# A change to a kernel

A Trainium2 kernel in raw Bass. Each change is traced through the code before it is run; then its result is given, and at the end why.

## The inputs

From the reference program:

~~~python
D_MODEL = 2048
BATCH = 1
SEQ = 256
DEPTH = 1
CHUNK = 64
D_MIX = D_MODEL
NORM_EPS = 1e-6
DSA_WIDTH = D_MIX // 2
DSA_HEAD_DIM = 128
DSA_HEADS = DSA_WIDTH // DSA_HEAD_DIM
IDX_HEADS = 16
IDX_DIM = 64
TOPK_MAX = 256
ROPE_THETA = 10000.0
RWKV_WIDTH = D_MIX - DSA_WIDTH
RWKV_HEAD_DIM = 64
RWKV_HEADS = RWKV_WIDTH // RWKV_HEAD_DIM
DECAY_LORA = 64
AICL_LORA = 64
GATE_LORA = 160
GN_EPS = 64e-5
N_GROUPS = 4
EXPERTS_PER_GROUP = 4
N_EXPERTS = N_GROUPS * EXPERTS_PER_GROUP
TOP_K_IN_GROUP = 2
D_EXPERT = 512
DSA_SPLITS = (DSA_WIDTH, DSA_WIDTH, DSA_WIDTH, IDX_HEADS * IDX_DIM, IDX_DIM, IDX_HEADS)
RWKV_SPLITS = (RWKV_WIDTH, DECAY_LORA, RWKV_WIDTH, RWKV_WIDTH, AICL_LORA, GATE_LORA)
DSA_COLS = sum(DSA_SPLITS)
RWKV_COLS = sum(RWKV_SPLITS)
IN_COLS = DSA_COLS + RWKV_COLS
A_HEADS = 8
A_EXPAND = 128
A_HEAD_V = 128
A_WIDTH = A_HEADS * A_EXPAND
A_CHUNK = 16
B_GROUPS = ((128, 1), (512, 4), (2048, 16))
B_HEADS_PER_GROUP = 4
B_HEAD_DIM = 64
C_WIDTH = 768
def setup_inputs(seed=0):
    out = dict(first_inputs(seed))
    for name, value in second_inputs(seed + 1).items():
        if name != "x":
            out[name + "_2"] = value
    return out
def setup_inputs(seed=0):
    import zlib
    import numpy as np
    out = dict(_drawn_inputs(seed))
    spreads = {}
    factors = {'q_gain': 7.277,
     'k_gain': 8.0,
     'k_k': 22.336,
     'k_a': 3.0,
     'ln_x_w': 6.824,
     'ln_x_b': 26.91,
     'b_route_group': 8.0,
     'b_route_expert': 29.315,
     'rel_bias_2': 49.662,
     'mix_norm_pre_2': 5.194,
     'mix_norm_post_2': 86.251,
     'b_gate_2': 37.926,
     'hgrn_norm_w_2': 53.989,
     'conv_b_2': 64.0,
     'conv_ln_g_2': 200.0,
     'conv_ln_b_2': 200.0,
     'mlp_norm_pre_2': 21.656,
     'mlp_norm_post_2': 88.651,
     'g_ffn': 4.797}
    for name, (base, spread) in spreads.items():
        noise = np.random.default_rng([zlib.crc32(name.encode()), seed]).standard_normal(out[name].shape)
        drawn = base * np.exp(spread * noise) if base else spread * noise
        out[name] = __import__('jax').numpy.asarray(drawn.astype(out[name].dtype))
    for name, factor in factors.items():
        out[name] = (out[name] * factor).astype(out[name].dtype)
    return out
~~~

## The kernel

This version passes the check below. Parts that the changes do not touch are left out, as marked.

~~~python
from contextlib import ExitStack
import numpy as np
import concourse.bass as bass
from concourse import mybir
F32 = mybir.dt.float32
F32R = mybir.dt.float32r
U32 = mybir.dt.uint32
ALU = mybir.AluOpType
ACT = mybir.ActivationFunctionType
AX = mybir.AxisListType
P = 128
D = 2048
S = 256
T = S // P
KT = D // P
# ... lines 16 to 18 left out
NB = 512
HD, NH = 128, 8
IH, ID = 16, 64
# ... lines 22 to 24 left out
QCH = 64
# ... lines 26 to 30 left out
NG, EPG = 4, 4
NE = NG * EPG
FE = 512
SLICES = 16
GH, GK = 8, 128
GW = GH * GK
BH, BD = 12, 64
# ... lines 38 to 117 left out
class Ring:
# ... lines 119 to 123 left out
    def load(self, sp, slot, src, k, cols=NB):
# ... lines 125 to 132 left out
    def rest(self, sp, src, iters, body, slots=RING):
        per, base = body // slots, [n - 1 for n in self.loads]
        if iters > 1:
            with sp.Fori(0, iters - 1) as i:
                for j in range(slots, body + slots):
                    ap = src(i, j) if j < body else src(i + 1, j - body)
                    self.load(sp, j % slots, ap, i * per + (base[j % slots] + j // slots + 1), ap.shape[-1])
        for j in range(slots, body):
            ap = src(iters - 1, j)
            self.load(sp, j % slots, ap, base[j % slots] + (iters - 1) * per + j // slots + 1, ap.shape[-1])
        for n in range(slots):
            self.loads[n] = base[n] + iters * per
# ... lines 145 to 149 left out
class Split:
    HALF = KC // 2
    def __init__(self, stage, ring, act, body, ready=None, slots=RING):
        self.ring, self.act, self.body, self.nc = ring, act, body, stage.chip.nc
        self.ready, self.slots = ready is not None, slots
        self.w = [stage.sb(f"w_{n}", [P, 4, self.HALF, NB], F32R) for n in ("hi", "lo")]
        self.a = ready if self.ready else [stage.sb(f"a_{n}", [P, KT, S], F32R) for n in ("hi", "lo")]
        self.hi_done, self.lo_done, self.half_used, self.act_hi, self.act_lo = (
            stage.sem(n) for n in ("hi_done", "lo_done", "half_used", "act_hi", "act_lo"))
    def parts(self, k, t):
        tt = slice(t * P, (t + 1) * P)
        return self.a[0][:, k, tt], self.a[1][:, k, tt]
    def begin_scalar(self, sc, cols=lambda j: NB):
        for q in range(4):
            ks = slice(q * KC, (q + 1) * KC)
# ... lines 165 to 167 left out
    def begin_vector(self, ve, cols=lambda j: NB):
        for q in range(4):
            ks = slice(q * KC, (q + 1) * KC)
# ... lines 171 to 173 left out
            if q < 2:
                self.lo(ve, q, 0, cols(q))
    def begin_tensor(self, pe):
        pe.sem_inc(self.half_used, 2)
    def chunks(self, make, engine, i, first, last, cols=lambda j: NB):
        for j in range(first, last):
# ... lines 180 to 188 left out
    def hi_half(self, sc, j, half, i, cols=NB):
# ... lines 190 to 195 left out
        ks = slice(half * self.HALF, (half + 1) * self.HALF)
        self.nc.scalar.copy(self.w[0][:, self._half(j, half), :, 0:cols],
                            ring.buf[:, slot, ks, 0:cols]).then_inc(self.hi_done, 1)
    def hi(self, sc, j, i, cols=NB):
        for half in range(2):
            self.hi_half(sc, j, half, i, cols)
    def lo_half(self, ve, j, half, i, cols=NB):
        ve.wait_ge(self.hi_done, self._halves(j, half, i))
        ks, q = slice(half * self.HALF, (half + 1) * self.HALF), self._half(j, half)
        self.nc.vector.tensor_tensor(self.w[1][:, q, :, 0:cols], self.ring.buf[:, j % self.slots, ks, 0:cols],
                                     self.w[0][:, q, :, 0:cols].bitcast(F32), ALU.subtract).then_inc(self.lo_done, 1)
    def lo(self, ve, j, i, cols=NB):
        for half in range(2):
            self.lo_half(ve, j, half, i, cols)
    def use_half(self, pe, j, half, i, out, parts, k0, first, last, cols=NB, tiles=T):
# ... lines 211 to 213 left out
        for k in range(self.HALF):
            kk = half * self.HALF + k
            w_hi, w_lo = (w[:, self._half(j, half), k, 0:cols] for w in self.w)
            for t in range(tiles):
                a_hi, a_lo = parts(k0 + kk, t)
                passes = [(a_hi, w_hi), (a_hi, w_lo)] + ([] if a_lo is None else [(a_lo, w_hi)])
                for n, (a, w) in enumerate(passes):
                    mm = self.nc.tensor.matmul(out(t), a, w, start=(first and k == n == 0),
                                               stop=(last and k == self.HALF - 1 and n == len(passes) - 1))
        mm.then_inc(self.half_used if half == 0 else self.ring.free[j % self.slots], 1)
    def use(self, pe, j, i, out, parts, k0, first, last, cols=NB, tiles=T):
        for half in range(2):
            self.use_half(pe, j, half, i, out, parts, k0, first and half == 0, last and half == 1, cols, tiles)
# ... lines 227 to 243 left out
class Chip:
    def __init__(self, nc, ctx, dram):
# ... lines 246 to 248 left out
        self.ring = Ring(nc, lambda n: ctx.enter_context(nc.semaphore(n)),
                         ctx.enter_context(nc.sbuf_tensor("ring", [P, RING, KC, NB], F32)))
        self.cols = ctx.enter_context(nc.sbuf_tensor("cols", [P, P], F32))
    def c(self, name):
        at, n = COL[name]
        return self.const[:, at:at + n]
class Stage:
# ... lines 256 to 259 left out
    def __exit__(self, *error):
        if error[0] is None:
# ... lines 262 to 265 left out
    def sb(self, name, shape, dt=F32):
        return self.ctx.enter_context(self.chip.nc.sbuf_tensor(f"{self.name}_{name}", shape, dt))
# ... lines 268 to 316 left out
def normed(chip, name, x, out, gain, shift=None):
    nc = chip.nc
    with Stage(chip, name) as st:
# ... lines 320 to 324 left out
        with nc.Block() as block:
            @block.scalar
            def _(sc):
# ... lines 328 to 330 left out
                for g in range(0, groups, 2):
                    sc.wait_ge(turned, g + 1)
                    for k in (2 * g, 2 * g + 1):
                        ins = nc.scalar.activation(out[:, k], chip.psum[:, g % 4, k % 2 * S:(k % 2 + 1) * S],
                                                   ACT.Identity, scale=gain[:, k:k + 1],
                                                   bias=0.0 if shift is None else shift[:, k:k + 1])
                    ins.then_inc(left, 1)
            @block.vector
            def _(ve):
# ... lines 340 to 345 left out
                for g in range(1, groups, 2):
                    ve.wait_ge(turned, g + 1)
                    for k in (2 * g, 2 * g + 1):
                        ins = nc.vector.tensor_scalar(out[:, k], chip.psum[:, g % 4, k % 2 * S:(k % 2 + 1) * S],
                                                      gain[:, k:k + 1], 0.0 if shift is None else shift[:, k:k + 1],
# ... lines 351 to 363 left out
def project(chip, name, act, weights, width, dst, first_row, next_weights):
# ... lines 365 to 367 left out
    cols = lambda j: width
    rows = dst[first_row:first_row + S].rearrange("(t p) (b n) -> b p t n", p=P, n=width)
    with Stage(chip, name) as st:
# ... lines 371 to 374 left out
        with nc.Block() as block:
# ... lines 376 to 412 left out
            def _(ve):
# ... lines 414 to 420 left out
                with ve.Fori(0, iters - 1) as i:
                    for b in range(per):
                        split.chunks(split.lo, ve, i, b * KC + 2, (b + 1) * KC + 2, cols)
                        copy(b, i)
                for b in range(per):
                    split.chunks(split.lo, ve, iters - 1, b * KC + 2, min((b + 1) * KC + 2, body), cols)
                    copy(b, iters - 1)
        ring.used(iters, body)
class Modulation:
# ... lines 430 to 434 left out
        at = CC["c_2"][0]
        self.c = lambda k: chip.cols[:, at + k:at + k + 1].broadcast_to([P, 32])
        self.bank = lambda part: chip.psum[:, 6 if part == 1 else 7]
# ... lines 438 to 464 left out
    def leave(self, sc):
        part, nc = self.left, self.chip.nc
        last = part * KT + KT - 1
        sc.wait_ge(self.chip.ring.free[last % RING], self.uses + (last - self.start) // RING + 2)
# ... lines 469 to 475 left out
def sparse_attention(chip, mixT, ada):
# ... lines 477 to 481 left out
    with Stage(chip, "dsa") as st:
# ... lines 483 to 598 left out
        with ExitStack() as inner:
# ... lines 600 to 608 left out
            scored, relued, added, dve, lg, masked, expd, normd, pt, pt_left, ov, ov_left = (
                st.sem(n) for n in ("scored", "relued", "added", "dve2", "logits", "masked", "expd", "normd",
# ... lines 611 to 614 left out
            with nc.Block() as block:
# ... lines 616 to 619 left out
                def _(pe):
                    n = 0
                    for t in range(T):
                        for h2 in range(IH // 2):
                            if n >= 2:
                                pe.wait_ge(relued, n - 1)
                            for j in range(2):
                                lo = j * ID
                                mm = nc.tensor.matmul(bank[:, 2 * (n % 2) + j, 0:keys(t)],
                                                      qiT[lo:lo + ID, h2, t * P:(t + 1) * P],
                                                      kiT[lo:lo + ID, 0:keys(t)], start=True, stop=True)
# ... lines 631 to 670 left out
                def _(sc):
                    n = 0
                    for t in range(T):
                        for h2 in range(IH // 2):
                            sc.wait_ge(scored, n + 1)
                            if n >= 2:
                                sc.wait_ge(added, n - 1)
# ... lines 678 to 707 left out
                def _(ve):
# ... lines 709 to 711 left out
                    for t in range(T):
                        for h2 in range(IH // 2):
                            ve.wait_ge(relued, n + 1)
                            for j in range(2):
# ... lines 716 to 721 left out
                                else:
                                    nc.vector.scalar_tensor_tensor(a, x, w[:, t, h:h + 1], a, ALU.mult,
                                                                   ALU.add).then_inc(added, 1)
                                    ve.wait_ge(added, n + 1)
                            n += 1
                        for c in range(2):
                            lo, adm = c * QCH, (2 * t + c + 1) * QCH
                            step(nc.vector.tensor_copy(work[lo:lo + QCH, t, 0:adm], acc[lo:lo + QCH, t, 0:adm]))
# ... lines 730 to 756 left out
def rwkv(chip, mixT, ada, next_weights):
    nc, d, bank = chip.nc, chip.dram, chip.psum
# ... lines 759 to 766 left out
    half = lambda i: slice(H * i, H * i + H)
    heads = lambda a: a.rearrange("p t (h c) -> p t h c", h=RH)
    with Stage(chip, "rw") as st:
# ... lines 770 to 802 left out
        head = lambda q, hp: slice((2 * q + hp) * RN, (2 * q + hp + 1) * RN)
# ... lines 804 to 813 left out
        at = lambda r0, a, n: d["proj1"][r0:r0 + S, DSA_COLS + a:DSA_COLS + a + n].rearrange("(t p) n -> p t n", p=P)
        mu_of = lambda a, n: row(d["rwkv_shift_mix"][:, a:a + n])
        with nc.Block() as block:
# ... lines 817 to 854 left out
            def _(ve):
# ... lines 856 to 910 left out
                for f in range(8):
                    t, qs = f // 4, slice(f // 2 % 2 * 4, f // 2 % 2 * 4 + 4)
# ... lines 913 to 1007 left out
            def _(pe):
# ... lines 1009 to 1034 left out
                for t in range(T):
                    tt = slice(t * P, (t + 1) * P)
# ... lines 1037 to 1040 left out
                    for b in range(2):
                        n = slice(b * 512, (b + 1) * 512)
# ... lines 1043 to 1071 left out
                for f in range(8):
# ... lines 1073 to 1075 left out
                    for q in range(4 * qh, 4 * qh + 4):
                        for cp in range(2):
                            ts = slice((2 * t + cp) * H, (2 * t + cp + 1) * H)
# ... lines 1079 to 1083 left out
                for t in range(T):
                    pe.wait_ge(masked, 5 + t)
                    for q in range(Q):
                        for cp in range(2):
                            ts = slice((2 * t + cp) * H, (2 * t + cp + 1) * H)
# ... lines 1089 to 1105 left out
                def make_y(i):
# ... lines 1107 to 1111 left out
                    for q in range(Q):
                        x, nt = slot(X, 0, g, q), slot(NT, 0, g, q)
                        for cp in range(2):
                            o = slice(q * H, (q + 1) * H)
# ... lines 1116 to 1166 left out
                for c in range(2 * T):
                    t, cp = divmod(c, 2)
                    s_bank, y_bank = (4, 5, 0, None)[c], 6 - 4 * t
                    if s_bank is not None:
# ... lines 1171 to 1193 left out
                    if s_bank is not None:
# ... lines 1195 to 1250 left out
def square_product(chip, st, act, weights, next_weights, load, begin, leave):
    ring, bank = chip.ring, chip.psum
# ... lines 1253 to 1255 left out
    pair = lambda b: slice((b % 2) * T, (b % 2) * T + T)
    with chip.nc.Block() as block:
        @block.sync
        def _(sp):
            load(sp)
            ring.rest(sp, weights, 1, body)
            if next_weights is not None:
# ... lines 1263 to 1277 left out
        def _(ve):
            split.begin_vector(ve)
            begin(ve)
            for b in range(D // NB):
                split.chunks(split.lo, ve, 0, b * KC + 2, min(b * KC + KC + 2, body))
                ring.done(ve, b * KC + KC - 1, 0, body)
                leave(slice(b * NB, (b + 1) * NB), bank[:, pair(b)]).then_inc(left, 1)
    ring.used(1, body)
def mix_output(chip, mixT, x1, weights, next_weights):
    nc, d = chip.nc, chip.dram
    with Stage(chip, "wout") as st:
        x_in = st.sem("x_in")
        def load_x(sp):
            sp.dma_start(x1[:], d["x"][0].rearrange("(t p) n -> p t n", p=P)).then_inc(x_in, 16)
        square_product(chip, st, mixT, weights, next_weights, load_x, lambda ve: ve.wait_ge(x_in, 16),
                       lambda n, pair: nc.vector.tensor_tensor(x1[:, :, n], x1[:, :, n], pair, ALU.add))
# ... lines 1294 to 1296 left out
    nc, bank = chip.nc, chip.psum
# ... lines 1298 to 1343 left out
class Routing:
    def __init__(self, ctx, nc):
        sb = lambda n, s, dt=F32: ctx.enter_context(nc.sbuf_tensor(f"rt_{n}", s, dt))
        self.parts = [sb(f"a_{n}", [P, KT, S], F32R) for n in ("hi", "lo")]
        self.slot_parts = [sb(f"s_{n}", [P, KT, SLOTS], F32R) for n in ("hi", "lo")]
        self.order = sb("order", [P, NG], mybir.dt.int32)
        self.share, self.slot_share = sb("share", [P, T, EPG]), sb("slot_share", [P, NG, EPG])
def route(chip, y, rt, back, gain, ada):
    nc, d, bank = chip.nc, chip.dram, chip.psum
    N = NG + NE
    with Stage(chip, "route") as st:
        w, b = st.sb("w", [P, KT, N]), st.sb("b", [P, N])
        w_parts = [st.sb(f"w_{n}", [P, KT, N], F32R) for n in ("hi", "lo")]
# ... lines 1357 to 1364 left out
        size, rank, of = st.sb("size", [P, NG]), st.sb("rank", [P, NG]), st.sb("of", [P, NG, NG])
# ... lines 1366 to 1374 left out
        block_of = lambda r: slice(AT[r], AT[r] + CAP[r])
        spare = (5, 6, 7, 0)
        gather = lambda k: bank[:, spare[k % 4], 0:SLOTS]
        with nc.Block() as block:
# ... lines 1379 to 1442 left out
            def _(ve):
# ... lines 1444 to 1477 left out
                step(nc.vector.tensor_scalar(rank[:], size[:], size[:, 0:1], 1.0, ALU.is_lt, ALU.add))
                for o in range(1, NG):
                    step(nc.vector.scalar_tensor_tensor(rank[:], size[:], size[:, o:o + 1], rank[:], ALU.is_lt, ALU.add))
                step(nc.vector.tensor_tensor(of[:], over(rank[:], 1, NG), over(slot[:, 0:NG], 2, NG), ALU.is_equal))
# ... lines 1482 to 1484 left out
                step(nc.vector.tensor_tensor(where[:], pick[:], over(rank[:], 1, T), ALU.mult))
                step(nc.vector.tensor_reduce(mine[:], where[:], AX.X, ALU.add))
                step(nc.vector.tensor_tensor(where[:], pick[:], ahead[:], ALU.mult))
                step(nc.vector.tensor_reduce(place[:], where[:], AX.X, ALU.add))
                step(nc.vector.tensor_scalar(place[:], place[:], 1.0, None, ALU.add))
                for r in range(NG):
                    step(nc.vector.scalar_tensor_tensor(where[:, :, r], mine[:], r + 1.0, place[:], ALU.is_equal, ALU.mult))
                for t in range(T):
                    for r in range(1, NG):
                        step(nc.vector.tensor_scalar(slots[:, t, block_of(r)], slot[:, 0:CAP[r]], where[:, t, r:r + 1],
                                                     None, ALU.is_equal))
                ve.sem_inc(slotted, 1)
                ve.wait_ge(exps, 2)
                step(nc.vector.tensor_reduce(gsum[:], gp[:], AX.X, ALU.add))
                step(nc.vector.reciprocal(gsum[:], gsum[:]))
                step(nc.vector.memset(big[:], -1.0))
                step(nc.vector.tensor_copy(big[:, :, 0:EPG], ep[:]))
                for t in range(T):
                    step(nc.vector.max(top[:, t], big[:, t]))
                    step(nc.vector.memset(key[:], GONE))
                    step(nc.vector.tensor_copy(key[:, 0:2], top[:, t, 0:2]))
                    step(nc.vector.match_replace(kept[:, t], key[:], big[:, t], 3e38))
                step(nc.vector.tensor_scalar(sel[:], kept[:, :, 0:EPG], 1e38, None, ALU.is_gt))
                step(nc.vector.tensor_tensor(ep[:], ep[:], sel[:], ALU.mult))
                step(nc.vector.tensor_reduce(share[:], ep[:], AX.X, ALU.add))
                step(nc.vector.reciprocal(share[:], share[:]))
                step(nc.vector.tensor_tensor(share[:], share[:], gsum[:], ALU.mult))
                step(nc.vector.tensor_tensor(ep[:], ep[:], over(share[:], 2, EPG), ALU.mult))
                ve.sem_inc(weighed, 1)
                step(nc.vector.tensor_scalar(mine[:], mine[:], 1.0, None, ALU.is_equal))
                step(nc.vector.tensor_tensor(rt.share[:], ep[:], over(mine[:], 2, EPG), ALU.mult))
                for k in range(KT):
                    ve.wait_ge(hi_made, k + 1)
                    nc.vector.scalar_tensor_tensor(rt.slot_parts[1][:, k], gather(k), gain[:, k:k + 1],
                                                   rt.slot_parts[0][:, k].bitcast(F32), ALU.mult,
                                                   ALU.subtract).then_inc(lo_made, 1)
                ve.wait_ge(backs, 2)
                for r in range(1, NG):
                    n, at = CAP[r], (r - 1) * S
                    step(nc.vector.tensor_copy(back[0:n, r - 1], bank[0:n, 3 + at // 512, at % 512:at % 512 + S]))
                    step(nc.vector.tensor_copy(rt.slot_share[0:n, r], bank[0:n, 1, r * EPG:(r + 1) * EPG]))
ROUNDS = ((1, 0), (1, 1), (1, 2), (0, 0), (1, 3), (2, 0), (2, 1), (0, 1),
          (2, 2), (2, 3), (3, 0), (0, 2), (3, 1), (3, 2), (3, 3), (0, 3))
def experts(chip, x1, rt, back, he, sums, source, next_weights):
    nc, ring, bank = chip.nc, chip.ring, chip.psum
    n_up, one = 8, 12
    last = len(ROUNDS) - 1
    body = len(ROUNDS) * one
    base = lambda s: n_up + s * one
    rank = lambda s: ROUNDS[s][0]
    tiles = lambda s: T if rank(s) == 0 else 1
    rows = lambda s: P if rank(s) == 0 else CAP[rank(s)]
    low = lambda s, b: (4 if b % 2 == 0 else 6) if rank(s) == 0 else 4 + b
    ends = lambda s: rank(s) > 0 and ROUNDS[s][1] == EPG - 1
    with Stage(chip, "moe") as st:
        split = Split(st, ring, None, body, ready=rt.parts)
        heT = [st.sb(f"heT_{n}", [P, KC, S], F32R) for n in ("hi", "lo")]
        act_done, he_done, turned, heT_hi, heT_lo, added, placed, returned = (
            st.sem(n) for n in ("act_done", "he_done", "turned", "heT_hi", "heT_lo", "added", "placed", "returned"))
        def parts(s):
            if rank(s) == 0:
                return split.parts
            at = slice(AT[rank(s)], AT[rank(s)] + rows(s))
            return lambda k, t: (rt.slot_parts[0][:, k, at], rt.slot_parts[1][:, k, at])
        he_parts = lambda s: lambda k, t: tuple(x[:, k, t * P:t * P + rows(s)] for x in heT)
        flat = lambda k: bank[:, 4 + k].rearrange("p (k s) -> p k s", k=2)
        one_tile = bank[:, 4].rearrange("p (k s) -> p k s", k=KC)
        with nc.Block() as block:
            @block.sync
            def _(sp):
                group = [sp.value_load(rt.order[0:1, r:r + 1], min_val=0, max_val=NG - 1) for r in range(NG)]
                def chunk(i, j):
                    s, q = divmod(j - n_up, one)
                    if s < 0:
                        s, q = 0, j
                    elif s < last and q < n_up:
                        s = s + 1
                    else:
                        q = q if s == last else q - n_up
                        return source(2, group[rank(s)] * EPG + ROUNDS[s][1], q)
                    return source(q // KC, group[rank(s)] * EPG + ROUNDS[s][1], q % KC)
                ring.first(sp, chunk)
                ring.rest(sp, chunk, 1, body)
# ... lines 1568 to 1578 stand in the diff
                            pe.wait_ge(added, 4 * s)
                        if b > 1 and rank(s) == 0:
# ... lines 1581 to 1586 stand in the diff
                    for k in range(KC):
                        for t in range(tiles(s)):
                            at = (k % 2 * T + t if rank(s) == 0 else k) * P
# ... lines 1590 to 1618 stand in the diff
                def f(s, j):
                    n = rows(s)
                    ring.done(sc, j, 0, body)
                    nc.scalar.activation(he[0:n, 0:tiles(s)], bank[0:n, 0:tiles(s)], ACT.Silu).then_inc(act_done, 1)
                def turned_hi(s):
                    sc.wait_ge(turned, s + 1)
                    if rank(s) == 0:
                        for k in range(2):
                            ins = nc.scalar.copy(heT[0][:, 2 * k:2 * k + 2], flat(k))
                    else:
                        ins = nc.scalar.copy(heT[0][:, :, 0:rows(s)], one_tile[:, :, 0:rows(s)])
                    ins.then_inc(heT_hi, 1)
                hi(0, 0, 6)
                f(0, 3)
                hi(0, 6, n_up + 2)
                for s in range(last):
                    turned_hi(s)
                    hi(base(s), 2, 6)
                    f(s + 1, base(s) + 3)
                    hi(base(s), 6, one + 2)
                turned_hi(last)
                hi(base(last), 2, KC)
            @block.vector
            def _(ve):
                lo = lambda j0, first, end: split.chunks(split.lo, ve, 0, j0 + first, j0 + end)
                def f(s):
                    r, e, n = *ROUNDS[s], rows(s)
                    ve.wait_ge(act_done, s + 1)
                    for t in range(tiles(s)):
                        share = rt.share[:, t, e:e + 1] if r == 0 else rt.slot_share[0:n, r, e:e + 1]
                        ins = nc.vector.scalar_tensor_tensor(he[0:n, t], he[0:n, t], share, bank[0:n, 2 + t],
                                                             ALU.mult, ALU.mult)
                    ins.then_inc(he_done, 1)
                def turned_lo(s):
                    ve.wait_ge(heT_hi, s + 1)
                    if rank(s) == 0:
                        for k in range(2):
                            ks = slice(2 * k, 2 * k + 2)
                            ins = nc.vector.tensor_tensor(heT[1][:, ks], flat(k), heT[0][:, ks].bitcast(F32), ALU.subtract)
                    else:
                        n = rows(s)
                        ins = nc.vector.tensor_tensor(heT[1][:, :, 0:n], one_tile[:, :, 0:n],
                                                      heT[0][:, :, 0:n].bitcast(F32), ALU.subtract)
                    ins.then_inc(heT_lo, 1)
                def add(s, b, j):
                    n, cols = rows(s), slice(b * NB, (b + 1) * NB)
                    ring.done(ve, j, 0, body)
                    if rank(s) == 0:
                        ins = nc.vector.tensor_tensor(x1[:, :, cols], x1[:, :, cols], bank[:, low(s, b):low(s, b) + 2],
                                                      ALU.add)
                    elif ROUNDS[s][1] == 0:
                        ins = nc.vector.tensor_copy(sums[0:n, cols], bank[0:n, low(s, b)])
                    else:
# ... lines 1672 to 1699 stand in the diff
    n_up = 4
    one = n_up + KC
    body, last = one * per, SLICES - 1
    rounds, left = divmod(last, per)
    pair = lambda b: 4 if b % 2 == 0 else 6
    base = lambda e: n_up + e * one
    at = lambda i, e, step, first: i * (per * step) + (e * step + first)
    with Stage(chip, "mlp") as st:
        split = Split(st, ring, act, body)
        act_, he = st.sb("act", [P, T, FE]), st.sb("he", [P, T, FE])
        heT = [st.sb(f"heT_{n}", [P, KC, S], F32R) for n in ("hi", "lo")]
        act_done, he_done, turned, heT_hi, heT_lo, added = (
            st.sem(n) for n in ("act_done", "he_done", "turned", "heT_hi", "heT_lo", "added"))
        he_parts = lambda k, t: tuple(x[:, k, t * P:(t + 1) * P] for x in heT)
        def steps(engine, step):
            with engine.Fori(0, rounds) as i:
                for e in range(per):
                    step(i, e)
            for e in range(left):
                step(rounds, e)
        with nc.Block() as block:
            @block.sync
            def _(sp):
                ring.rest(sp, weights, SLICES // per, body)
            @block.tensor
            def _(pe):
                def up(i, j0):
                    for j in range(n_up):
                        split.use(pe, j0 + j, i, lambda t, j=j: bank[:, 2 * (j // KC) + t], split.parts,
                                  j % KC * KC, j % KC == 0, j % KC == KC - 1)
                def down(i, e, j0):
                    pe.wait_ge(heT_lo, at(i, e, 1, 1))
                    for b in range(4):
                        if b > 0:
                            pe.wait_ge(added, at(i, e, 4, b))
                        split.use(pe, j0 + b, i, lambda t, b=b: bank[:, pair(b) + t], he_parts, 0, True, True)
                def turn_he(i, e):
                    pe.wait_ge(he_done, at(i, e, 1, 3))
                    for k in range(KC):
                        for t in range(T):
                            q = k % 2 * T + t
                            mm = nc.tensor.transpose(bank[:, 4 + k // 2, q * P:(q + 1) * P],
                                                     he[:, t, k * P:(k + 1) * P], chip.c("ident"))
                    mm.then_inc(turned, 1)
                def step(i, e):
                    up(i, base(e))
                    down(i, e, base(e) + n_up)
                    pe.wait_ge(added, at(i, e, 4, 4))
                    turn_he(i, e)
                split.begin_tensor(pe)
                up(0, 0)
                turn_he(0, -1)
                steps(pe, step)
                down(rounds, left, base(left))
            @block.scalar
            def _(sc):
                hi = lambda i, j0, first, end: split.chunks(split.hi, sc, i, j0 + first, j0 + end)
                def f(i, e, j):
                    ring.done(sc, j, i, body)
                    sc.wait_ge(he_done, at(i, e, 1, 2))
                    nc.scalar.activation(act_[:], bank[:, 0:2], ACT.Relu).then_inc(act_done, 1)
                def turned_hi(i, e):
                    sc.wait_ge(turned, at(i, e, 1, 1))
                    for k in range(2):
                        ins = nc.scalar.copy(heT[0][:, 2 * k:2 * k + 2], bank[:, 4 + k].rearrange("p (k s) -> p k s", k=2))
                    ins.then_inc(heT_hi, 1)
                def step(i, e):
                    turned_hi(i, e)
                    hi(i, base(e), 2, 6)
                    f(i, e, base(e) + 3)
                    hi(i, base(e), 6, one + 2)
                split.begin_scalar(sc)
                hi(0, 0, 2, 6)
                f(0, -1, 3)
                hi(0, 0, 6, n_up + 2)
                steps(sc, step)
                turned_hi(rounds, left)
                hi(rounds, base(left), 2, KC)
            @block.vector
            def _(ve):
                lo = lambda i, j0, first, end: split.chunks(split.lo, ve, i, j0 + first, j0 + end)
# ... lines 1781 to 1783 left out
                def turned_lo(i, e):
                    ve.wait_ge(heT_hi, at(i, e, 1, 1))
                    for k in range(2):
                        ks = slice(2 * k, 2 * k + 2)
                        ins = nc.vector.tensor_tensor(heT[1][:, ks], bank[:, 4 + k].rearrange("p (k s) -> p k s", k=2),
                                                      heT[0][:, ks].bitcast(F32), ALU.subtract)
                    ins.then_inc(heT_lo, 1)
                def add(i, e, b, j):
                    ring.done(ve, j, i, body)
                    ve.wait_ge(added, at(i, e, 4, b + 1))
                    cols = slice(b * NB, (b + 1) * NB)
                    nc.vector.tensor_tensor(out[:, :, cols], out[:, :, cols], bank[:, pair(b):pair(b) + 2],
                                            ALU.add).then_inc(added, 1)
                def step(i, e):
                    turned_lo(i, e)
                    lo(i, base(e), 2, n_up + 2)
                    f(i, e)
                    for b in range(4):
                        lo(i, base(e), n_up + 2 + b, n_up + 3 + b)
                        add(i, e, b, base(e) + n_up + b)
                ve.sem_inc(added, 1)
                ve.sem_inc(he_done, 1)
                split.begin_vector(ve)
                lo(0, 0, 2, n_up + 2)
# ... lines 1808 to 1810 left out
                for b in range(4):
                    if b < 2:
                        lo(rounds, base(left), 2 + b, 3 + b)
                    add(rounds, left, b, base(left) + b)
# ... lines 1815 to 1817 left out
        mm = nc.tensor.transpose(bank[:, q * P:(q + 1) * P], x, ident)
# ... lines 1819 to 1849 left out
class Ticks:
    def __init__(self, *parts):
        self.now, self.parts = 0, [[part, next(part)] for part in parts]
    def __call__(self):
        for item in self.parts:
            while item[1] is not None and item[1] <= self.now:
                item[1] = next(item[0], None)
        self.now += 1
    def rest(self):
        while any(due is not None for _, due in self.parts):
# ... lines 1860 to 1934 left out
        for x, at in ((self.a, self.C0), (self.g, self.C0 + CW)):
            sp.dma_start(x, d["proj2"][:, at:at + CW].rearrange("(t p) n -> p t n", p=P)).then_inc(self.ag_in, 16)
    def tensor(self, pe, bias):
        chip, nc, bank = self.chip, self.chip.nc, self.chip.psum
# ... lines 1939 to 1958 left out
        nc, bank = self.chip.nc, self.chip.psum
# ... lines 1960 to 1974 left out
        nc, bank, acc, step = self.chip.nc, self.chip.psum, self.acc, Steps(ve, self.dve)
# ... lines 1976 to 2016 left out
class Recurrence:
# ... lines 2018 to 2028 left out
        self.at, self.at01 = tiled(rooms.flat(2 * W, GH * T * P), P), tiled(rooms.slot(0, 0, GH * P), P)
# ... lines 2030 to 2043 left out
        self.after = start + self.FIRST + self.EACH * self.LEVELS
# ... lines 2045 to 2066 left out
    def tensor(self, pe, conv):
        nc, bank = self.chip.nc, self.chip.psum
# ... lines 2069 to 2078 left out
        for n in range(self.LEVELS + 1):
# ... lines 2080 to 2087 left out
            for g in range(GH):
                for t in range(T if n < self.LEVELS else 1):
                    m = g * T + t if n < self.LEVELS else g
                    ks = slice(t * P, (t + 1) * P)
                    qs = ks if n < self.LEVELS else slice(P, 2 * P)
# ... lines 2093 to 2111 left out
        nc, bank, step = self.chip.nc, self.chip.psum, Steps(sc, self.act)
# ... lines 2113 to 2162 left out
    def vector(self, ve):
        nc, bank, step = self.chip.nc, self.chip.psum, Steps(ve, self.dve)
        at_, n = CC["hgrn_lb_logits_2"]
        logits = self.chip.cols[:, at_:at_ + n]
        e, lb, la, l1, kT, pre, suf, qh, kh, at = (self.e, self.lb, self.la, self.l1, self.kT, self.pre, self.suf, self.qh,
                                                   self.kh, self.at)
# ... lines 2169 to 2207 left out
        for lvl in range(self.LEVELS):
# ... lines 2209 to 2217 left out
            if lvl < self.LEVELS - 1:
# ... lines 2219 to 2221 left out
                lo, hi = self.halves(suf, lvl)[0], self.halves(pre, lvl)[1]
                step(nc.vector.tensor_tensor(lo, lo, over(second, 2, h), ALU.add))
# ... lines 2224 to 2251 left out
class DilatedAttention:
# ... lines 2253 to 2286 left out
    def tensor(self, pe, hg):
        chip, nc, bank, n3 = self.chip, self.chip.nc, self.chip.psum, len(GROUPS)
# ... lines 2289 to 2296 left out
        def logits(m):
# ... lines 2298 to 2302 left out
            lo, n = BD * (s % 2), (t + 1) * P
            for g in range(n3):
                h = g * BGH + s
                mm = nc.tensor.matmul(bank[:, 4 + g // 2, g % 2 * S:g % 2 * S + n], self.qT[lo:lo + BD, h // 2, t * P:(t + 1) * P],
                                      self.kT[lo:lo + BD, h // 2, 0:n], start=True, stop=True)
# ... lines 2308 to 2336 left out
    def scalar(self, sc):
        nc, bank, n3 = self.chip.nc, self.chip.psum, len(GROUPS)
# ... lines 2339 to 2342 left out
        for m, (t, s) in enumerate(self.items):
# ... lines 2344 to 2360 left out
            rows = slice(BD * (s % 2), BD * (s % 2) + BD)
            nc.scalar.copy(self.yT[rows, GH + s // 2, t * P:(t + 1) * P], bank[rows, 7, 2 * P:3 * P]).then_inc(self.ov_left, 1)
    def vector(self, ve):
        nc, bank, n3, step = self.chip.nc, self.chip.psum, len(GROUPS), Steps(ve, self.dve)
# ... lines 2365 to 2382 left out
def second_mixers(chip, yT, weights, next_weights):
    nc, ring, d, bank = chip.nc, chip.ring, chip.dram, chip.psum
# ... lines 2385 to 2387 left out
    cols = lambda j: W2 if j < n_in * KC else NB
    rows = d["proj2"].rearrange("(t p) (b n) -> b p t n", p=P, n=W2)
    pair = lambda n: slice(n % 2 * T, n % 2 * T + T)
# ... lines 2391 to 2497 left out
def merge(chip, yT, merged, weights, next_weights):
    nc, ring, d, bank = chip.nc, chip.ring, chip.dram, chip.psum
# ... lines 2500 to 2503 left out
    with Stage(chip, "mg") as st:
# ... lines 2505 to 2508 left out
        with nc.Block() as block:
# ... lines 2510 to 2527 left out
            def _(pe):
                split.begin_tensor(pe)
                for j in range(body):
                    i, c = divmod(j, KC)
                    for half in range(2):
                        k = c * KC + half * split.HALF
                        b = next(b for b, (lo, hi) in enumerate(spans) if lo <= k < hi)
                        u = 3 * i + b
                        first, last = k == spans[b][0], k + split.HALF == spans[b][1]
                        if first and u >= 4:
                            pe.wait_ge(used, u - 3)
                        split.use_half(pe, j, half, 0, lambda t: bank[:, pair(u) + t], split.parts, c * KC, first, last)
# ... lines 2540 to 2554 left out
            def _(ve):
# ... lines 2556 to 2560 left out
                for i in range(rounds):
                    j = i * KC
                    split.chunks(split.lo, ve, 0, j + 2, min(j + 4, body))
# ... lines 2564 to 2566 left out
                    split.chunks(split.lo, ve, 0, j + 4, min(j + 5, body))
                    split.half_done(ve, j + 2)
                    product(i, 1)
                    split.chunks(split.lo, ve, 0, j + 5, min(j + 6, body))
# ... lines 2571 to 2584 left out
def residual(chip, name, x, y, part, post):
    nc, d = chip.nc, chip.dram
    with Stage(chip, name) as st:
# ... lines 2588 to 2591 left out
        with nc.Block() as block:
            @block.sync
            def _(sp):
                at = slice(part * D, (part + 1) * D)
# ... lines 2596 to 2616 left out
def load_order(d):
    win, wout = weight_blocks(d["w_in"][0], W1), weight_blocks(d["w_out"][0], NB)
    gate = d["w_e_gate"][0].rearrange("e (c k p) n -> e c p k n", p=P, k=KC)
    up = d["w_e_up"][0].rearrange("e (c k p) n -> e c p k n", p=P, k=KC)
    down = d["w_e_down"][0].rearrange("e (k p) (b n) -> e b p k n", p=P, n=NB)
    def staggered(i, j, n_up, per):
        one = n_up + KC
        m, q = i * per + (j - n_up) // one, (j - n_up) % one
# ... lines 2625 to 2628 left out
        return (True, m + 1, q) if q < n_up else (False, m, q - n_up)
    def expert(kind, e, q):
        return (gate, up, down)[kind][bass.ds(e, 1), q].rearrange("b p k n -> (b p) k n")
# ... lines 2632 to 2650 left out
def program(nc, d):
    src = load_order(d)
    with ExitStack() as ctx:
# ... lines 2654 to 2670 left out
        x1 = ctx.enter_context(nc.sbuf_tensor("x1", [P, T, D], F32))
        mix_output(chip, actT, x1, src["wout"], ada.source)
        ada.begin()
        with ExitStack() as moe:
            rt = Routing(moe, nc)
            y = actT[:].rearrange("p (t k) s -> p t (k s)", t=T)
            normed_parts(chip, "norm_ffn", x1, y, rt.parts, gain("g_ffn"), ada)
            he, sums = y[:, 0, 0:T * FE].rearrange("p (t n) -> p t n", t=T), y[:, 1]
            back = y[:, 0, T * FE:T * FE + (NG - 1) * S].rearrange("p (r s) -> p r s", s=S)
            route(chip, y, rt, back, gain("g_ffn"), ada)
            ada.end(96)
            experts(chip, x1, rt, back, he, sums, src["moe"], src["stream"])
        with ExitStack() as second:
# ... lines 2684 to 2686 left out
            normed(chip, "norm_mix2", x1, actT, part(1), part(0))
# ... lines 2688 to 2692 left out
            residual(chip, "res1", x1, y1, 2, "mix_norm_post_2")
            normed(chip, "norm_mlp", x1, h2T, part(4), part(3))
# ... lines 2695 to 2700 left out
            residual(chip, "res2", x1, y2, 5, "mlp_norm_post_2")
        with Stage(chip, "store_x") as st:
            stored = st.sem("stored")
            with nc.Block() as block:
                @block.sync
                def _(sp):
                    sp.dma_start(d["out"][0].rearrange("(t p) n -> p t n", p=P), x1[:]).then_inc(stored, 16)
# ... lines 2708 to 2740 left out
~~~

## The check

Each version is built for the chip and then run in the instruction-level simulator with its race detector on. The run must end, and the outputs must be finite and agree with the reference within bounds. A version can fail by a data race, a semaphore race, a deadlock, NaN or inf, wrong values, a read of memory that it has not written, or a refusal by the build. The simulator fills memory that was never written with NaN and refuses most reads of bytes that still belong to an earlier tile. The race detector takes semaphore waits and drains, with what follows from them, as order. Queue order serves between TensorE's matmuls and transposes, except in the row-tile case below; on another engine it does not order a compute instruction's write after an earlier compute instruction's read, whatever the distance. It also counts as data races, when nothing orders them, two engines on one PSUM bank and 32-partition quadrant, reads included; two matmuls from different row tiles of one tiling mode into one bank and quadrant; and two Pool instructions in which different Q7 cores both read or both write the same 16 partitions, the cores being counted from each operand's start partition. A wait on an engine's compute instruction covers its earlier compute instructions. Most reads of SBUF or PSUM bytes last written under another tensor's name are refused, padding included.

## Change 1, to the kernel above

~~~diff
--- before.py
+++ after.py
@@ -1568,11 +1568,13 @@
                 ring.first(sp, next_weights, FEW)
             @block.tensor
             def _(pe):
-                def up(s, j0):
+                def up(s, j0, ended=None):
                     for j in range(n_up):
                         split.use(pe, j0 + j, 0, lambda t, j=j: bank[0:rows(s), 2 * (j // KC) + t], parts(s),
                                   j % KC * KC, j % KC == 0, j % KC == KC - 1, tiles=tiles(s))
-                def down(s, j0):
+                        if ended is not None and j % 2:
+                            give_back(ended, j // 2, 4)
+                def down(s, j0, ended=None):
                     pe.wait_ge(heT_lo, s + 1)
                     for b in range(4):
                         if b == 1 and s:
@@ -1581,6 +1583,8 @@
                             pe.wait_ge(added, 4 * s + b - 1)
                         split.use(pe, j0 + b, 0, lambda t, b=b: bank[0:rows(s), low(s, b) + t], he_parts(s), 0, True, True,
                                   tiles=tiles(s))
+                        if ended is not None:
+                            give_back(ended, b, 0)
                 def turn_he(s):
                     n = rows(s)
                     pe.wait_ge(he_done, s + 1)
@@ -1590,29 +1594,29 @@
                             mm = nc.tensor.transpose(bank[:, 4 + (k // 2 if rank(s) == 0 else 0), at:at + n],
                                                      he[0:n, t, k * P:(k + 1) * P], chip.c("ident")[0:n, 0:n])
                     mm.then_inc(turned, 1)
-                def give_back(s):
+                def give_back(s, b, low_bank):
                     r, n = rank(s), rows(s)
-                    pe.wait_ge(added, 4 * s + 4)
-                    for b in range(4):
-                        if b > 1:
-                            pe.wait_ge(returned, 4 * (r - 1) + b - 1)
-                        for t in range(T):
-                            mm = nc.tensor.matmul(bank[:, 4 + b % 2 * 2 + t], back[0:n, r - 1, t * P:(t + 1) * P],
-                                                  sums[0:n, b * NB:(b + 1) * NB], start=True, stop=True)
-                        mm.then_inc(placed, 1)
-                    pe.wait_ge(returned, 4 * r)
+                    if b == 0:
+                        pe.wait_ge(added, 4 * s + 4)
+                        pe.wait_ge(heT_lo, s + 2)
+                    if b > 1:
+                        pe.wait_ge(returned, 4 * (r - 1) + b - 1)
+                    for t in range(T):
+                        mm = nc.tensor.matmul(bank[:, low_bank + b % 2 * 2 + t], back[0:n, r - 1, t * P:(t + 1) * P],
+                                              sums[0:n, b * NB:(b + 1) * NB], start=True, stop=True)
+                    mm.then_inc(placed, 1)
                 split.begin_tensor(pe)
                 up(0, 0)
                 turn_he(0)
                 for s in range(last):
-                    up(s + 1, base(s))
+                    ended = s - 1 if s and ends(s - 1) else None
+                    up(s + 1, base(s), ended)
+                    if ended is not None:
+                        pe.wait_ge(returned, 4 * rank(ended))
                     down(s, base(s) + n_up)
-                    if ends(s):
-                        give_back(s)
-                    else:
-                        pe.wait_ge(added, 4 * s + 3)
+                    pe.wait_ge(added, 4 * s + 3)
                     turn_he(s + 1)
-                down(last, base(last))
+                down(last, base(last), last - 1)
             @block.scalar
             def _(sc):
                 hi = lambda j0, first, end: split.chunks(split.hi, sc, 0, j0 + first, j0 + end)
@@ -1672,28 +1676,28 @@
                         ve.wait_ge(added, 4 * s)
                         ins = nc.vector.tensor_tensor(sums[0:n, cols], sums[0:n, cols], bank[0:n, low(s, b)], ALU.add)
                     ins.then_inc(added, 1)
-                def give_back(s):
-                    for b in range(4):
-                        cols = slice(b * NB, (b + 1) * NB)
-                        ve.wait_ge(placed, 4 * (rank(s) - 1) + b + 1)
-                        nc.vector.tensor_tensor(x1[:, :, cols], x1[:, :, cols], bank[:, 4 + b % 2 * 2:6 + b % 2 * 2],
-                                                ALU.add).then_inc(returned, 1)
+                def give_back(s, b, low_bank):
+                    cols, at = slice(b * NB, (b + 1) * NB), low_bank + b % 2 * 2
+                    ve.wait_ge(placed, 4 * (rank(s) - 1) + b + 1)
+                    nc.vector.tensor_tensor(x1[:, :, cols], x1[:, :, cols], bank[:, at:at + 2], ALU.add).then_inc(returned, 1)
                 lo(0, 0, n_up + 2)
                 f(0)
                 for s in range(last):
                     turned_lo(s)
-                    lo(base(s), 2, n_up + 2)
+                    for b in range(4):
+                        lo(base(s), 2 + 2 * b, 4 + 2 * b)
+                        if s and ends(s - 1):
+                            give_back(s - 1, b, 4)
                     f(s + 1)
                     for b in range(4):
                         lo(base(s), n_up + 2 + b, n_up + 3 + b)
                         add(s, b, base(s) + n_up + b)
-                    if ends(s):
-                        give_back(s)
                 turned_lo(last)
                 for b in range(4):
                     if b < 2:
                         lo(base(last), 2 + b, 3 + b)
                     add(last, b, base(last) + b)
+                    give_back(last - 1, b, 0)
         ring.used(1, body)
 def feed_forward(chip, act, out, weights, per):
     nc, ring, bank = chip.nc, chip.ring, chip.psum
~~~

### Trace

1. The diff, in order.
   - PE `up` gains `ended`. After odd `j` it issues `give_back(ended, j // 2, 4)` on banks 4-7.
   - PE `down` gains `ended`. After each `b` it issues `give_back(ended, b, 0)` on banks 0-3.
   - PE `give_back` handles one `b` per call. At `b == 0` it waits `added` 4s+4 and `heT_lo` s+2. For `b > 1` it waits `returned`. It increments `placed`.
   - PE main loop: the give-back of round s-1 runs inside `up(s + 1)`, and `returned` is waited before `down(s)`. `added` 4s+3 is now waited in every round. The final `down` carries `last - 1`.
   - VE `give_back` handles one `b` with banks `at:at + 2`, updates `x1`, and increments `returned`.
   - VE main loop: the `lo` calls are split in pairs with give-backs between them. In the tail, `give_back(last - 1, b, 0)` follows `add(last, b, ...)`.

2. Which rounds end a rank? From `ROUNDS`, `ends(s)` holds at s=4 (1,3), s=9 (2,3) and s=14 (3,3), with `last` = 15. PE takes `ended` = 4 at s=5 and 9 at s=10, and the tail takes 14. VE tests `s and ends(s - 1)`, giving s=5 and 10, then the tail. `placed` reaches 4, 8 and 12 on both sides, and every give-back has its partner.

3. Middle trip s=5, PE banks. `up(6)` writes banks 0 and 2 and the give-back writes 4-7. The last users of 4-7 are `add(4, b)`, reading banks 4 to 7, and the transposed he of round 5 in bank 4. `pe.wait_ge(added, 20)` covers the first. `pe.wait_ge(heT_lo, 6)` covers `turned_lo(5)`, which itself waited `heT_hi` 6, so the scalar read is covered too. For b=2 the wait is `returned` 1 and for b=3 `returned` 2, which release banks 4,5 and 6,7. Before `down(5)`, `returned` 4 clears all four banks. At s=10 the numbers are `added` 40, `heT_lo` 11, and `returned` 5, 6 and 8. No bank is shared without a wait.

4. Can s=5 lock up? VE does `lo` of chunks 2,3 and waits `placed` 1. PE supplies it after chunks 0,1, whose low parts were made in the previous round by `lo(base(s), n_up + 2 + b, ...)`, which runs two chunks ahead. VE then does chunks 4,5 and waits `placed` 2, which comes after PE chunks 2,3. PE chunks 4,5 are ready, and `returned` 1 was given after `placed` 1. At b=3 VE does chunks 8,9, which reuse the halves of 6,7. PE runs 6,7 before the last give-back and needs only `returned` 2 there, from b=1. No cycle appears in the printed lines.

5. `sums` at s=5. PE reads `sums[0:n, ...]` in the four give-backs. The next writer is `add(5, 0)`, a `tensor_copy` into `sums`. VE has by then waited `placed` 4 in `give_back(4, 3, 4)`, so every matmul reading `sums` is complete. At s=10 the same holds with `placed` 8.

6. `x1` at s=5. VE `give_back(4, b)` reads and writes `x1[:, :, cols]`. The previous writer is `add(3, b)`. The path is VE `added`, then PE `wait_ge(added, 20)`, then `placed`, then VE `wait_ge(placed, ...)`. This covers `add(3, b)` and all of `add(4, ...)`. The next writer is `add(7, b)`. It waits `ring.done`, which comes from PE work issued after `pe.wait_ge(returned, 4)`. Ordered both ways.

7. The removed `else`. `turn_he(s + 1)` now follows `added` 4s+3 even after an ending round. `turn_he(5)` writes bank 4, `turn_he(10)` bank 4, and `turn_he(15)` banks 4,5. The readers `add(s, 0)` and `add(s, 1)` used banks 4 and 5 and are covered by 4s+3. Bank 7, read by `add(s, 3)`, is not written by the transpose. Closed.

8. Tail banks. `down(15)` is rank 0 and writes banks 4,5 for even b and 6,7 for odd b. The give-backs write 0,1 for even b and 2,3 for odd b. Banks 0-3 were last read by the Silu and by VE `f(15)`. PE waited `he_done` 16 in `turn_he(15)`, which follows `act_done` 16, so both reads are finished. Banks 0,1 are reused at b=2 after `returned` 9 and banks 2,3 at b=3 after `returned` 10. The banks are clean.

9. Tail progress. VE at b=0 does `lo` of chunk 2, `add(15, 0)`, then waits `placed` 9. PE needs `added` 60 and `heT_lo` 16 for it, and both are past. At b=2 PE needs `added` 61 and `returned` 9, both produced by VE's b=0 trip. No hang.

10. Tail `x1`. VE executes, for b=0:
    - `add(15, 0)`: `x1[:, :, 0:512] = x1 + bank[4:6]`, incrementing `added` to 61;
    - `ve.wait_ge(placed, 4 * 2 + 0 + 1)`, that is 9;
    - `give_back(14, 0, 0)`: `x1[:, :, 0:512] = x1 + bank[0:2]`.

    Does `placed` 9 imply that `add(15, 0)` has finished? PE's route to it is `split.use` of chunk b=0, `wait_ge(added, 60)`, `wait_ge(heT_lo, 16)`, two matmuls, then the increment. `added` 60 is the end of `add(14, 3)`. Nothing there waits for 61. PE can post `placed` 9 before `add(15, 0)` has even started, so the wait may pass at once.

11. Does another wait help? For b=1 PE waits only `added` 60 in `down`, and `give_back` has no `returned` wait. For b=2 `down` waits `added` 61, while the pair on columns 1024:1536 needs 63. For b=3 it waits 62, while 64 is needed. The `returned` 9 and 10 waits cover VE instructions up to the give-backs of b=0 and b=1 only. The VE side of `add` has `wait_ge(added, 4*s)` only in the branch for `sums`, and for rank 0 that branch is not taken. Between `add(15, b)` and `give_back(14, b, 0)` the sole wait is on `placed`.

12. Does the VectorE queue serve as the order? The Trainium skill's VectorE page says that the DRAIN between two DVE operations does not make a same-engine read-after-write safe, and that it needs a semaphore or another operation between. The check takes only waits and drains as order outside TensorE. The second instruction reads and rewrites exactly the columns that the first wrote, with no drain in between and no wait that covers the first. The old version had PE wait `added` 4s+4 before any `placed`, so this pair had an order that the tail now lacks.

13. Weighing. The rounds at s=5 and s=10, the PSUM banks, `sums` and the counts all close. The open fault is the read-after-write and write-after-write on `x1` between `add(15, b)` and `give_back(14, b, 0)`, for all four b. It depends on no data, since the missing edge is absent on every schedule. `added`, `placed` and `returned` only rise, each by one engine's compute instructions, so a semaphore race on them is not indicated. The forecast is a data race in SBUF on `x1`, met in the last expert round.

Verdict before the run: it fails with a data race (chance of passing: 6 in 100).

### Result

The version failed with a data race.

~~~text
RaceCondition: Single-core race (core 0)
READ(x1) without proper synchronization with prior op WRITE(x1) which is DVE instruction #1174, but this READ is only synchronized with DVE instructions through #1171.
Prior Instruction I-12517 : DVE TensorTensor wait:S[slot4_free]>=51 out=[dt.float32@x1_set:[[4096, 128], [2048, 2], [1, 512]]] in=[dt.float32@x1_set:[[4096, 128], [2048, 2], [1, 512]], dt.float32@psum_set+2048:[[4096, 128], [1, 1024]]] op=AluOpType.add  update:S[moe_added]++1
Current Instruction I-12519 : DVE TensorTensor wait:S[moe_placed]>=9 out=[dt.float32@x1_set:[[4096, 128], [2048, 2], [1, 512]]] in=[dt.float32@x1_set:[[4096, 128], [2048, 2], [1, 512]], dt.float32@psum_set:[[4096, 128], [1, 1024]]] op=AluOpType.add  update:S[moe_returned]++1
~~~

## Why change 1 failed

Another version passed the same check. Against the failing version:

~~~diff
--- before.py
+++ after.py
@@ -1679,6 +1679,8 @@
                 def give_back(s, b, low_bank):
                     cols, at = slice(b * NB, (b + 1) * NB), low_bank + b % 2 * 2
                     ve.wait_ge(placed, 4 * (rank(s) - 1) + b + 1)
+                    if low_bank == 0:
+                        ve.wait_ge(added, 4 * last + b + 1)
                     nc.vector.tensor_tensor(x1[:, :, cols], x1[:, :, cols], bank[:, at:at + 2], ALU.add).then_inc(returned, 1)
                 lo(0, 0, n_up + 2)
                 f(0)
~~~

In the tail, VectorE runs `add(last, b, base(last) + b)` and then `give_back(last - 1, b, 0)`. Both read and rewrite `x1[:, :, cols]` with the same columns. For b=0 the add raises `added` to 61, while the give-back waits only for `placed` 4·2+0+1 = 9.

TensorE posts that 9 after waiting `added` 4·14+4 = 60 and `heT_lo` 16. Neither covers `add(15, 0)`. This matches I-12517, an add from `psum_set+2048` (bank 4), followed by I-12519, waiting `moe_placed` >= 9. The message gives the rule: the read is synchronized with DVE only through #1171, and the write is #1174.

Before the change the order was reversed: `give_back(14)` came first, and `pe.wait_ge(returned, 4 * r)`, 12, stood before the last transposes and `down`, so `add(15, b)` followed it through `ring.done`.

The repair `ve.wait_ge(added, 4 * last + b + 1)` waits 61 to 64, exactly each add's own completion, for the tail calls only. It is a real ordering.

The Trainium skill's VectorE page says the DRAIN does not make a same-engine read-after-write safe. Its measured stale cases read a `[P,1]` statistic or a tile's last columns. Here the reader starts again at the head of 2 by 512 columns, so harm on a chip is unsettled; not run.

The trace in hindsight. The forecast was right, by the right cause. Steps 10 and 11 decided it: `placed` 9 needs only `added` 60 and `heT_lo` 16, and b=1, 2, 3 need 62, 63, 64 against 60, 61, 62.

Step 12 is false in "The old version had PE wait `added` 4s+4 before any `placed`, so this pair had an order". For s=14 that wait is 60, covers `add(14, ...)` only, and still stands in the tail. The old protection was `pe.wait_ge(returned, 4 * r)`, 12, with the give-back ahead of `add(15, b)`.

The report shows b=0; the other three are likely the same. The passing version adds only the wait, so it supports the closings of steps 3 to 9 for the checker. Step 4's half reuse rested on left-out lines.

To carry over. When a deferred update is moved behind another VectorE update of the same columns, check that some wait reaches the completion count of that newer update, or that an explicit drain stands between the two; a TensorE semaphore whose own waits stop at the round before does not order them.
